# A change to a kernel

A Trainium2 kernel in Tile. Each change is traced through the code before it is run; then its result is given, and at the end why.

## The inputs

From the reference program:

~~~python
D_MODEL = 1024
BATCH = 1
SEQ = 512
DEPTH = 1
NSA_HEADS = 8
NSA_KV_GROUPS = 2
NSA_HEAD_DIM = 64
NSA_WIDTH = NSA_HEADS * NSA_HEAD_DIM
NSA_KV_WIDTH = NSA_KV_GROUPS * NSA_HEAD_DIM
CMP_LEN = 32
CMP_STRIDE = 16
CMP_HIDDEN = 256
SEL_BLOCK = 64
SEL_TOPN = 16
WINDOW = 512
Q_BLOCK = 128
ROPE_THETA = 500000.0
ROPE_DIM = NSA_HEAD_DIM // 4
RET_HEADS = 4
RET_QK_DIM = 128
RET_V_DIM = 256
RET_QK_WIDTH = RET_HEADS * RET_QK_DIM
RET_V_WIDTH = RET_HEADS * RET_V_DIM
RET_CHUNK = 128
RET_ROPE_BASE = 10000.0
RMS_EPS = 1e-6
GN_EPS = 1e-6
PROJ_SIZES = (
    NSA_WIDTH,
    NSA_KV_WIDTH,
    NSA_KV_WIDTH,
    NSA_KV_WIDTH,
    NSA_KV_WIDTH,
    NSA_KV_WIDTH,
    NSA_KV_WIDTH,
    NSA_HEADS * 3,
    NSA_WIDTH,
    RET_QK_WIDTH,
    RET_QK_WIDTH,
    RET_V_WIDTH,
    RET_V_WIDTH,
    D_MODEL,
    D_MODEL,
)
PROJ_TOTAL = sum(PROJ_SIZES)
kernel_name = "hybrid_nsa_retention_gated_block"
_drawn_inputs = setup_inputs
def setup_inputs(seed: int = 0) -> dict:
    key = jax.random.key(seed)
    ks = jax.random.split(key, 16)
    f32 = jnp.float32
    nrm = lambda k, shape, fan_in: jax.random.normal(k, shape, f32) * (fan_in ** -0.5)
    cmp_in = CMP_LEN * NSA_HEAD_DIM
    return {
        "x": jax.random.normal(ks[0], (BATCH, SEQ, D_MODEL), f32),
        "norm_pre": 1.0 + 0.05 * jax.random.normal(ks[1], (D_MODEL,), f32),
        "w_in": nrm(ks[2], (D_MODEL, PROJ_TOTAL), D_MODEL),
        "b_nsa_gate": 0.1 * jax.random.normal(ks[3], (NSA_HEADS * 3,), f32),
        "cmp_pe_k": 0.02 * jax.random.normal(ks[4], (CMP_LEN, NSA_HEAD_DIM), f32),
        "cmp_w1_k": nrm(ks[5], (cmp_in, CMP_HIDDEN), cmp_in),
        "cmp_w2_k": nrm(ks[6], (CMP_HIDDEN, NSA_HEAD_DIM), CMP_HIDDEN),
        "cmp_pe_v": 0.02 * jax.random.normal(ks[7], (CMP_LEN, NSA_HEAD_DIM), f32),
        "cmp_w1_v": nrm(ks[8], (cmp_in, CMP_HIDDEN), cmp_in),
        "cmp_w2_v": nrm(ks[9], (CMP_HIDDEN, NSA_HEAD_DIM), CMP_HIDDEN),
        "w_nsa_o": nrm(ks[10], (NSA_WIDTH, D_MODEL), NSA_WIDTH),
        "w_ret_o": nrm(ks[11], (RET_V_WIDTH, D_MODEL), RET_V_WIDTH),
        "w_out": nrm(ks[12], (D_MODEL, D_MODEL), D_MODEL),
        "norm_post": 1.0 + 0.05 * jax.random.normal(ks[13], (D_MODEL,), f32),
    }
def setup_inputs(seed=0):
    import zlib
    import numpy as np
    out = dict(_drawn_inputs(seed))
    spreads = {}
    factors = {'b_nsa_gate': 8.0, 'cmp_pe_k': 64.0, 'cmp_pe_v': 8.0}
    for name, (base, spread) in spreads.items():
        noise = np.random.default_rng([zlib.crc32(name.encode()), seed]).standard_normal(out[name].shape)
        drawn = base * np.exp(spread * noise) if base else spread * noise
        out[name] = __import__('jax').numpy.asarray(drawn.astype(out[name].dtype))
    for name, factor in factors.items():
        out[name] = (out[name] * factor).astype(out[name].dtype)
    return out
~~~

## The kernel

This version passes the check below. Parts that the changes do not touch are left out, as marked.

~~~python
from contextlib import ExitStack
import numpy as np
import concourse.bass as bass
import concourse.tile as tile
from concourse import mybir
from concourse._compat import with_exitstack
from concourse.masks import make_identity
FT = mybir.dt.float32
FR = mybir.dt.float32r
BF = mybir.dt.bfloat16
AF = mybir.ActivationFunctionType
OP = mybir.AluOpType
AX = mybir.AxisListType
PSUM = bass.MemoryType.PSUM
P = 128
SEQ, D = 512, 1024
NT = SEQ // P
KD = D // P
NEG = -3.0e38
GH = [1.0 - 2.0 ** (-5.0 - h) for h in range(4)]
C_Q, C_A, C_C, C_Z = 0, 512, 1024, 1304
C_QR, C_KR, C_VR, C_ZR, C_MA, C_MB = 1816, 2328, 2840, 3864, 4888, 5912
NR, NW = 4, 9
PLAN = (("Z", 0), ("MA", 0), ("ZR", 0), ("QK", 0), ("VR", 0), ("ZR", 1), ("QK", 1), ("VR", 1),
        ("MB", 0), ("NO", 0), ("RO", 0), ("MA", 1), ("MB", 1), ("NO", 1), ("RO", 1))
MAIN = 9
LAG, PE_LAG = 55.0, 60.0
TAIL = {"act": 110.0, "dve": 82.0, "pool": 45.0}
MARGIN = 50.0
SOON = 2
ISSUE = 8.0
SLACK = 700.0
WAKE = 7
DVE_BIAS = 400
class Order:
    def __init__(self):
        self.now = 0.0
        self.eng = {"act": 0.0, "dve": 0.0, "pool": 0.0, "dma": 0.0}
        self.ring = 500.0
        self.flying = [0.0] * 8
        self.port = 0.0
        self.after = 0.0
        self.cos, self.n = [], 0
        self.flags = set()
    def spawn(self, gen, prio):
        self.cos.append([prio, self.n, 0.0, gen])
        self.n += 1
    def need(self, *names):
        return lambda: all(n in self.flags for n in names)
    def pe(self, cost, r=0.0, after=0.0):
        cost += 0.0 if after else self.after
        self.after = after
        self.now = max(self.now, r + LAG) + cost
        return self.now + 170.0
    def begin(self, e, r=0.0, port=False):
        return max(self.eng[e], r + LAG, self.port if port else 0.0)
    def op(self, e, cost, r=0.0, port=False):
        self.eng[e] = self.begin(e, r, port) + cost + ISSUE
        if port:
            self.port = self.eng[e]
        return self.eng[e] + TAIL[e]
    def dma(self, nbytes, r=0.0, n=1):
        for _ in range(n):
            self.ring = max(self.ring, r + LAG, self.flying.pop(0) + LAG) + 475
            self.eng["dma"] = max(self.eng["dma"], self.ring + 625) + nbytes / n / 380.0
            self.flying.append(self.eng["dma"] + 910)
        return self.eng["dma"] + 910
    def run(self):
        while self.cos:
            best = None
            for c in sorted(self.cos, key=lambda c: (c[0]() if callable(c[0]) else c[0], c[1])):
                w, e = c[2] if isinstance(c[2], tuple) else (c[2], None)
                if callable(w):
                    if not w():
                        continue
                    w = 0.0
                w += LAG + (0.0 if c[0] == MAIN else MARGIN)
                if e:
                    w = max(w, self.eng[e] - SLACK)
                if w <= self.now:
                    best = c
                    break
                if best is None or w < best_w:
                    best, best_w = c, w
            assert best is not None, f"nothing can be issued {[c[3].__name__ for c in self.cos]} {sorted(self.flags)}"
            if isinstance(best[2], tuple):
                self.now = max(self.now, best[2][0] + LAG, self.eng[best[2][1]] - SLACK)
            elif not callable(best[2]):
                self.now = max(self.now, best[2] + LAG)
            try:
                best[2] = next(best[3])
                if best[2] is None:
                    best[2] = 0.0
            except StopIteration:
                self.cos.remove(best)
class Ring:
    def __init__(self, items, lag=0.0):
        self.free, self.lag = [(0.0, x) for x in items], lag
    def get(self):
        while not self.free:
            yield lambda: bool(self.free)
        r, x = self.free.pop(0)
        yield r + self.lag
        return x
    def put(self, x, r=0.0):
        self.free.append((r, x))
@with_exitstack
def block_kernel(ctx: ExitStack, tc, x, xT, x0s, ws, small, w2s, norm_post, rope_r, dmask, out):
    nc = tc.nc
    V, S, G, T, DMA = nc.vector, nc.scalar, nc.gpsimd, nc.tensor, nc.sync
    sp = ctx.enter_context(tc.tile_pool(name="small", bufs=1))
    cp = ctx.enter_context(tc.tile_pool(name="const", bufs=1))
    cp.tile([P, 48], FT, name="pad")
    wp = ctx.enter_context(tc.tile_pool(name="wts", bufs=1))
    hp_ = ctx.enter_context(tc.tile_pool(name="hT", bufs=1))
    bp = ctx.enter_context(tc.tile_pool(name="big", bufs=1))
    rp = ctx.enter_context(tc.tile_pool(name="raw", bufs=1))
    ep = ctx.enter_context(tc.tile_pool(name="end", bufs=1))
    pp = ctx.enter_context(tc.tile_pool(name="ps", bufs=1, space=PSUM))
    ctx.enter_context(tc.manual_schedule())
    arena_f = bp.tile([P, 42 * 256], FT, name="arena_f")
    arena_r = bp.tile([P, 70 * 256], FR, name="arena_r")
    def at(kb, n, dt=FT):
        o = int(kb * 256)
        return (arena_r if dt == FR else arena_f)[:, o:o + n]
    def f(ap):
        return ap.bitcast(FT)
    banks = [pp.tile([P, 512], FT, name=f"bank{i}") for i in range(8)]
    ACC, PS, PT, PO = (Ring(b, PE_LAG) for b in (banks[0:2], banks[2:4], banks[4:6], banks[6:8]))
    od = Order()
    def size(a):
        n = 1
        for k in a.shape[1:]:
            n *= k
        return n
    def far(a):
        return a.space == PSUM
    def near(*aps):
        return not any(far(a) for a in aps)
    def act_ns(o, i, k=0):
        return 0.833 * size(o) + (51 if far(i) else 93) + 93 * k
    def copy_ns(o, i, k=0):
        return (1.042 if far(i) else 0.521) * size(o) + 69 + 61 * k
    def lazy(*vals):
        return sum(v is not None and not isinstance(v, (int, float)) for v in vals)
    def act(o, i, func=AF.Copy, r=0.0, **kw):
        S.activation(o, i, func, **kw)
        return od.op("act", act_ns(o, i, lazy(kw.get("bias"), kw.get("scale"))) + (95 if "accum_out" in kw else 0), r)
    def cp_any(o, i, r=0.0):
        cd = copy_ns(o, i)
        if od.begin("act", r) + act_ns(o, i) <= od.begin("dve", r, near(i)) + cd + DVE_BIAS:
            return act(o, i, r=r)
        V.tensor_copy(o, i)
        return od.op("dve", cd, r, near(i))
    def tt(o, a, b, op, r=0.0, e="dve"):
        (V if e == "dve" else G).tensor_tensor(o, a, b, op=op)
        if op == OP.pow:
            return od.op(e, 300 + 164 * size(o), r, True)
        return od.op(e, (1.042 * size(o) + 69) if e == "dve" else (2.36 * size(o) + 77), r, e == "pool" or near(o, a, b))
    def ts(o, a, s1, s2, op0, op1=None, r=0.0):
        if op1 is None:
            V.tensor_scalar(o, a, s1, None, op0=op0)
        else:
            V.tensor_scalar(o, a, s1, s2, op0=op0, op1=op1)
        return od.op("dve", copy_ns(o, a, lazy(s1, s2)), r, near(o, a))
    def stt(o, a, s, b, op0, op1, r=0.0):
        V.scalar_tensor_tensor(o, a, s, b, op0=op0, op1=op1)
        return od.op("dve", 1.042 * size(o) + 69 + 61 * lazy(s), r, near(o, a, b))
    def recip(o, a, r=0.0):
        V.reciprocal(o, a)
        return od.op("dve", 8.3 * size(o) + 66, r)
    def mm(ps, a, b, start, stop, r=0.0, cost=None):
        T.matmul(ps, a, b, start=start, stop=stop)
        return od.pe(cost or (0.4418 * size(b) + 2 if size(b) > 64 else 112 if a.shape[-1] > 64 else 54), r)
    def tr(ps, a, idn, r=0.0):
        T.transpose(ps, a, idn)
        return od.pe(86 if a.dtype == FR else 108, r, 45.0 if a.dtype == FR else 31.0)
    def mm3(ps, ah, al, bh, bl, first, last, r=0.0):
        mm(ps, ah, bh, first, False, r)
        mm(ps, ah, bl, False, False)
        return mm(ps, al, bh, False, last)
    def sub_split(lo, src, hi, r, e="dve"):
        return tt(lo, src, f(hi), OP.subtract, r, e)
    rsrow = bp.tile([P, SEQ], FT, name="rsrow")
    V.memset(rsrow[:, 0:P], 0.0)
    ident = cp.tile([P, P], FT, name="ident")
    make_identity(nc, ident)
    identr = cp.tile([P, P], FR, name="identr")
    V.tensor_copy(identr, ident)
    identp = ep.tile([P, P], FT, name="identp")
    V.tensor_copy(identp.rearrange("p (l c) -> p l c", l=16), ident.rearrange("p (c l) -> p l c", l=16))
    nhalf = cp.tile([P, 4], FT, name="nhalf")
    G.memset(nhalf, -0.5)
    hTh = hp_.tile([P, KD, SEQ], FR, name="hTh")
    hTl = hp_.tile([P, KD, SEQ], FR, name="hTl")
# ... lines 196 to 198 left out
    VS = at(32, 2048, FR).rearrange("p (t b g s c) -> p t b g s c", t=NT, b=2, g=2, s=2)
    Xs = [at(44 + 8 * i, 2048, FR).rearrange("p (l s c) -> p l s c", l=16, s=2) for i in range(2)]
    PHL = Ring([at(o, 1024, FR) for o in (60, 64, 40)])
    PC = Ring([at(68, 512, FR)[0:96]])
# ... lines 203 to 207 left out
    VR = [Ring([(at(o, 512, FR), at(o + 2, 512, FR)) for o in os]) for os in ((12, 8), ())]
    Rh, Rl = at(40, 512, FR), at(42, 512, FR)
    AHL = Ring([(at(60 + 2 * i, 256, FR), at(61 + 2 * i, 256, FR)) for i in range(2)])
    KNHL = Ring([(at(64 + 2 * i, 256, FR), at(65 + 2 * i, 256, FR)) for i in range(2)])
    gah = at(44, 2048, FR).rearrange("p (j c) -> p j c", j=4)
    gal = at(52, 2048, FR).rearrange("p (j c) -> p j c", j=4)
    MO_H = [at((32 if i < 4 else 36) + 2 * i, 512, FR) for i in range(8)]
    MO_L = [at((60 if i < 4 else 44) + 2 * i, 512, FR) for i in range(8)]
# ... lines 216 to 219 left out
    Xv = at(28, 1024).rearrange("p (l g c) -> p l g c", l=16, g=2)
    KD6 = Ring([at(32 + 3 * i, 768) for i in range(2)])
    KD2 = Ring([at(8 + i, 256) for i in range(2)])
    NAT = Ring([bp.tile([P, 512], FT, name=f"nat{i}") for i in range(4)])
    PR = Ring([at(8 + 2 * i, 512) for i in range(8)])
    SMC = Ring([(at(27, 256).rearrange("p (h c) -> p h c", h=8), at(24, 768).rearrange("p (h c) -> p h c", h=8))])
    rtab = at(28, 512)
    zt = [[at((8 if hp else 30) + 2 * t, 512) for t in range(NT)] for hp in range(2)]
    kf = [at(38 + t, 256) for t in range(NT)]
    GB = Ring([at(16 + 2 * i, 512) for i in range(2)])
    AM = Ring([at(24 + i, 256) for i in range(2)])
    Rf = at(26, 512)
    sgs = [bp.tile([P, 512], FT, name=f"sg{i}") for i in range(4)] + [at(o, 512) for o in (30, 32, 34, 36)]
    npost = at(20, D)
    XR = [at(o, D) for o in (0, 4, 24, 0)]
    OT = [at(o, D) for o in (8, 12, 16, 28)]
    loads, off = [], 0
    for pieces in stream_shape():
        loads.append((off, pieces))
        off += P * sum(pieces)
    raws, parts, done = [], [], []
    WC = [tuple(at(44, 4480, FR)[:, (2 * p + i) * 280:(2 * p + i + 1) * 280] for i in range(2)) for p in range(KD)]
    def in_ring(p):
        return min(p, KD) + max(p - 2 * KD, 0)
    hook = {}
    def load_next():
        i = len(raws)
        if i < len(loads):
            raw = rp.tile([P, 1024], FT, name="raw", tag="raw", bufs=NR)
            o, c, r = loads[i][0], 0, parts[2 * (i - NR) + 1][2] if i >= NR else 0.0
            for j, n in enumerate(loads[i][1]):
                DMA.dma_start(raw[:, c:c + n], ws[o:o + P * n].rearrange("(p n) -> p n", p=P))
                e = od.dma(P * n * 4, r)
                o, c = o + P * n, c + n
                if i + j == 0:
                    load_xT(0)
            raws.append((raw, e))
            for fn in hook.get(i, ()):
                fn()
    def used_up(r):
        done.append(r)
    nxt = [0]
    def splitter():
        for i, (_, pieces) in enumerate(loads):
            n = sum(pieces)
            for k in range(2):
                p = 2 * i + k
                own = KD <= p < 2 * KD
                yield lambda: own or in_ring(p) < in_ring(len(done)) + NW
                while len(raws) <= i:
                    yield lambda: len(raws) > i or len(raws) < NR or len(parts) > 2 * (len(raws) - NR) + 1
                    if len(raws) <= i:
                        load_next()
                r = max(raws[i][1], done[-1] if done and not own else 0.0)
                yield r, "act"
                m = n // 2
                src = raws[i][0][:, k * m:(k + 1) * m]
                if own:
                    hi, lo = WC[p - KD]
                else:
                    hi = wp.tile([P, 512], FR, name="whi", tag="whi", bufs=NW)
                    lo = wp.tile([P, 512], FR, name="wlo", tag="wlo", bufs=NW)
                vh, vl = hi[:, :m], lo[:, :m]
                if p:
                    e = cp_any(vh, src, r)
                else:
                    V.tensor_copy(vh, src)
                    e = od.op("dve", copy_ns(vh, src), r, True)
                od.spawn(split_lo(p, hi, lo, src, vh, vl, e), rank(p))
                nxt[0] = p + 1
                yield
    def split_lo(p, hi, lo, src, vh, vl, r):
        yield lambda: rank(p)() == 0 or od.eng["dve"] <= od.now + SLACK
        yield r
        r = sub_split(vl, src, vh, r)
        yield lambda: len(parts) == p
        parts.append((hi, lo, r))
        if p % 2 and len(raws) <= p // 2 + NR:
            load_next()
    used, wanted = [0], [0]
    def rank(p):
        return lambda: 0 if p <= wanted[0] + SOON else 4
    class Block:
        def __init__(self, nk, n):
            self.base, self.nk, self.n = used[0], nk, n
            used[0] += nk
        def views(self, kt):
            hi, lo, r = parts[self.base + kt]
            return hi[:, :self.n], lo[:, :self.n], r
        def ready(self, kt):
            i = self.base + kt
            wanted[0] = max(wanted[0], i)
            return parts[i][2] + PE_LAG if i < len(parts) else (lambda: i < len(parts))
    def nat(blk, t, n, last, lh=None, ll=None, c0=0, wait=None):
        ps = yield from ACC.get()
        lh = lh or (lambda kt: hTh[:, kt, t * P:(t + 1) * P])
        ll = ll or (lambda kt: hTl[:, kt, t * P:(t + 1) * P])
        for kt in range(blk.nk):
            if wait:
                yield from wait(kt)
            yield blk.ready(kt)
            yield blk.ready(kt)
# ... lines 322 to 326 left out
        return ps, e
    def tra(blk, j, last, mh, ml):
        ps = yield from ACC.get()
        for kt in range(blk.nk):
            yield blk.ready(kt)
            wh, wl, r = blk.views(kt)
            c = slice(j * P, (j + 1) * P)
            mm(ps, wh[:, c], mh(kt), kt == 0, False, r)
            mm(ps, wh[:, c], ml(kt), False, False)
            e = mm(ps, wl[:, c], mh(kt), False, kt == blk.nk - 1)
            if last:
                used_up(e)
        return ps, e
    hT_of = (lambda kt: hTh[:, kt, :]), (lambda kt: hTl[:, kt, :])
    x0 = ep.tile([P, KD + 256], FT, name="x0")
    gp = x0[:, 0:KD]
    cst = cp.tile([P, NT * 32 + 24 + 32], FT, name="cst")
    ss = cp.tile([P, NT], FT, name="ss")
    rs3 = cp.tile([P, 3, NT], FT, name="rs3")
    xTr, hready = [0.0] * KD, [0.0] * KD
    xr_, rsr, rwr = {}, [0.0], [0.0]
    def load_xT(k):
        c0 = 0 if k else 256
        DMA.dma_start(xTf[k][:, c0:], xT[k * P:(k + 1) * P, c0:])
        xTr[k] = od.dma(P * (SEQ - c0) * 4)
    def load_x(t):
        r = max(hready[0:2]) if t == NT - 1 else 0.0
        DMA.dma_start(xt[t], x[t * P:(t + 1) * P, :])
        xr_[t] = od.dma(P * D * 4, r)
    def h_split():
        for k in range(KD):
            yield lambda: xTr[k] > 0
            for c, v in h_parts(k):
                yield xTr[k], "act"
                e = act(hTh[:, k, c], v, r=xTr[k], scale=gp[:, k:k + 1])
            od.spawn(h_low(k, e), 0)
    def h_parts(k):
        return ((slice(0, 256), x0[:, KD:KD + 256]), (slice(256, 512), xTf[0][:, 256:512])) if k == 0 else ((slice(0, 512), xTf[k]),)
    def h_low(k, e):
        for c, v in h_parts(k):
            yield e, "dve"
            hready[k] = stt(hTl[:, k, c], v, gp[:, k:k + 1], f(hTh[:, k, c]), OP.mult, OP.subtract, e)
        od.flags.add(f"h{k}")
    def norms():
        for t in range(NT):
            yield lambda: t in xr_
            yield xr_[t], "act"
            e = act(xt[t], xt[t], AF.Square, scale=1.0 / 32.0, accum_out=ss[:, t:t + 1], r=xr_[t])
        yield e, "dve"
        e = ts(ss, ss, 1e-6, None, OP.add, r=e)
        e = tt(rs3[:, 0, :], ss, nhalf, OP.pow, e, "pool")
        yield e, "dve"
        ts(rs3[:, 1, :], rs3[:, 0, :], -0.125, None, OP.mult, r=e)
        rsr[0] = ts(rs3[:, 2, :], rs3[:, 0, :], 0.5, None, OP.mult, r=e)
        od.flags.add("rs")
        yield e + 20000.0
        ps = yield from PT.get()
        for t in range(NT):
            e = tr(ps[:, t * P:(t + 1) * P], rs3[:, 0, t:t + 1].broadcast_to([P, P]), ident, rsr[0])
        yield e, "act"
        rwr[0] = act(rsrow, ps, r=e)
        PT.put(ps, rwr[0])
        od.flags.add("rsrow")
    def rs(t, i=0):
        return rs3[:, i, t:t + 1]
    maskp = cp.tile([P, 512], FT, name="maskp")
    cmask = cp.tile([P, NT, 32], FT, name="cmask")
    ropen = cst[:, 0:NT * 32].rearrange("p (t c) -> p t c", t=NT)
    bg = cst[:, NT * 32:NT * 32 + 24]
    gate = cp.tile([P, NT, 24], FT, name="gate")
    kc = cp.tile([P, 2, 2, 32], FR, name="kc")
    vcs = cp.tile([96, 2, 2, 64], FR, name="vcs")
# ... lines 399 to 401 left out
    def dup(a, n=2):
        return a.unsqueeze(1).broadcast_to([P, n, a.shape[-1]])
# ... lines 404 to 407 left out
        t1, t2 = (at(41 + 0.5 * i, n * 16).rearrange(pat, **kw) for i in range(2))
        def bc(a):
            c = a.shape[-1]
            for _ in shape:
                a = a.unsqueeze(1)
            return a.broadcast_to([P, *shape, c])
        ix = (slice(None),) * (1 + len(shape))
        lo, hi, al = ix + (slice(0, 8),), ix + (slice(8, 16),), ix + (slice(0, 16),)
# ... lines 416 to 419 left out
    def doubled(kn, a, b, kd, r):
        n = (b - a) // 64
        V.tensor_copy(kd.rearrange("p (a r c) -> p a r c", a=n, r=2),
                      kn[:, a:b].rearrange("p (a c) -> p a c", c=64).unsqueeze(2).broadcast_to([P, n, 2, 64]))
        return od.op("dve", 0.53 * n * P + 70, r, True)
    def keysT(kd, off, br, t, r):
        ps = yield from PT.get()
        yield r + PE_LAG
# ... lines 428 to 437 left out
    def vals(src, br, t, r):
        for g in range(2):
            sv = src[:, g * 64:(g + 1) * 64]
            e = act(VS[:, t, br, g, g, :], sv, r=r)
            e = sub_split(VS[:, t, br, g, 1 - g, :], sv, VS[:, t, br, g, g, :], e)
        return e
# ... lines 444 to 489 left out
    def tail_z(j, ps, e):
        yield od.need("rsrow")
        th = yield from NAT.get()
        yield max(e, rwr[0]), "dve"
        e = tt(szn[:, j, :], ps, rsrow, OP.mult, e)
        ACC.put(ps, e)
        yield e, "act"
        e = act(th, szn[:, j, :], AF.Tanh, r=e, scale=0.5)
        yield e, "dve"
        e = stt(szn[:, j, :], th, 1.0, szn[:, j, :], OP.add, OP.mult, e)
        NAT.put(th, e)
        od.flags.add(f"Z{j}")
    def gates():
        yield od.need("C0", "C1", "C2", "C3")
        e = act(gate, gate, AF.Tanh, scale=0.5)
        yield e, "dve"
        ts(gate, gate, 0.25, 0.25, OP.mult, OP.add, e)
        od.flags.add("gate")
    def x_split(i):
        X, xs = (Xk, Xv)[i], Xs[i]
        yield od.need("A0", "A1", "A2", "A3", "edges")
        v = X.rearrange("p l g c -> p l (g c)")
        e = act(xs[:, :, 0, :], v)
        yield e, "dve"
        xr[i] = sub_split(xs[:, :, 1, :], v, xs[:, :, 0, :], e)
        od.flags.add(f"xs{i}")
        if "xs0" in od.flags and "xs1" in od.flags:
            load_rtab(0, max(xr))
# ... lines 518 to 521 left out
        blk = Block(8, 512)
# ... lines 523 to 613 left out
    avs = {}
    def av(t, g, st, mv, r):
        a = avs[t, g]
        e = mm(a["po"], st, mv, a["n"] == 0, a["n"] == a["total"] - 1, r)
        a["n"] += 1
        a["e"] = e
        return e
    def att_cmp(t):
# ... lines 622 to 633 left out
        mx = sp.tile([P, 8], FT, name="mx", tag="mx", bufs=2)
# ... lines 635 to 641 left out
        zc = sp.tile([P, 8], FT, name="zc", tag="zc", bufs=2)
# ... lines 643 to 666 left out
    def att_head(t, g, brs, j, slot):
# ... lines 668 to 676 left out
        stat = sp.tile([P, 6], FT, name="stat", tag="stat", bufs=12)
# ... lines 678 to 738 left out
    def att_unit(t, g, brs, slots):
        yield lambda: all("r" in s for s in slots)
        todo = [(br, b, kt) for b, br in enumerate(brs) for kt in range(t + 1)]
        for i, (br, b, kt) in enumerate(todo):
            od.spawn(att_block(t, g, br, b, kt, slots, i == len(todo) - 1), 2)
    def att_out():
        for t, g in ((t, g) for t in reversed(range(NT)) for g in range(2)):
            yield lambda: (t, g) in avs
            a = avs[t, g]
            po = yield from PO.get()
            a["po"] = po
            od.spawn(att_sum(t, g, po), 1)
# ... lines 751 to 755 left out
        low = yield from NAT.get()
# ... lines 757 to 766 left out
        if all(n in od.flags for n in ATT):
# ... lines 768 to 774 left out
    ATT = tuple(f"att{t}{g}" for t in range(NT) for g in range(2))
# ... lines 776 to 780 left out
        sg = yield from NAT.get()
# ... lines 782 to 791 left out
    def load_rtab(i, r):
        rtr[0] = od.dma(P * 2048, r)
        DMA.dma_start(rtab, rope_r[i // 4, i % 4 * P:(i % 4 + 1) * P, :])
# ... lines 795 to 798 left out
        t1 = yield from NAT.get()
        t2 = yield from NAT.get()
# ... lines 801 to 829 left out
    def ret(hp, t, ps, e):
# ... lines 831 to 872 left out
        ea = e
# ... lines 874 to 895 left out
        mv = sp.tile([P, 2, 2], FT, name="mv", tag="mv", bufs=2)
        rv = sp.tile([P, 2], FT, name="rv", tag="rv", bufs=2)
        for a in range(2):
            st = sp.tile([P, 6], FT, name="st", tag="st", bufs=4)
# ... lines 900 to 910 left out
        yield od.need(f"zr{hp}{t}")
        yield max(e, zr[t]), "dve"
        e = tt(gb, gb, zt[hp][t], OP.mult, e)
        pt = yield from PT.get()
        yield e + PE_LAG
        for a in range(4):
            e = tr(pt[:, a * P:(a + 1) * P], gb[:, a * P:(a + 1) * P], ident)
        GB.put(gb, e)
        yield e, "act"
        v = pt.rearrange("p (a c) -> p a c", a=4)
        sl = (slice(None), slice(hp * 4, hp * 4 + 4), slice(t * P, (t + 1) * P))
        e = act(gbh[sl], v, r=e)
        yield e, "dve"
        e = sub_split(gbl[sl], v, gbh[sl], e)
        PT.put(pt, e)
        gbr[0] = e
        od.flags.add(f"ret{hp}{t}")
    gbr = [0.0]
    def ret_state(hp, t, pr, e):
# ... lines 930 to 932 left out
        else:
            for a in range(2):
                c = slice(a * 256, (a + 1) * 256)
                e = stt(Rf[:, c], Rf[:, c], float(np.float32(GH[hp * 2 + a] ** 128)), pr[:, c], OP.mult, OP.add, e)
        PS.put(pr, e)
        yield e, "act"
        e = act(Rh, Rf, r=e)
        yield e, "dve"
        rr[0] = sub_split(Rl, Rf, Rh, e)
        od.flags.add(f"retR{hp}{t}")
    RETA = tuple(f"ret{hp}{t}" for hp in range(2) for t in range(NT))
    def tail_m(half, i, ps, e):
        if half == 0 and i >= 4:
            yield od.need(f"ret0{i - 4}")
        if half == 1:
            yield od.need(*[f"mg{k}" for k in range(4)])
        yield e, "dve"
        e = tt(sgs[i], ps, rsrow, OP.mult, e)
        ACC.put(ps, e)
        yield e, "act"
        e = act(sgs[i], sgs[i], AF.Tanh, r=e, scale=0.5)
        sgr[i] = e
        od.flags.add(f"sg{half}{i}")
    sgr = [0.0] * 8
    def ga_split():
        yield od.need(*RETA)
        for j in range(4):
            e = act(gah[:, j, :], szn[:, j, :])
            yield e, "pool"
            gar[0] = sub_split(gal[:, j, :], szn[:, j, :], gah[:, j, :], e)
        od.flags.add("ga")
        for t in range(2):
            DMA.dma_start(XR[t], x[t * P:(t + 1) * P, :])
        DMA.dma_start(XR[2], x[2 * P:3 * P, :])
        DMA.dma_start(npost, norm_post.rearrange("(o n) -> o n", o=1).broadcast_to([P, D]))
    gar = [0.0]
    def tail_ya(half, ft, ps, e):
        yield od.need(f"sg{half}{ft}")
        yield max(e, sgr[ft]), "dve"
        e = stt(sgs[ft], sgs[ft], 1.0, ps, OP.add, OP.mult, e)
        ACC.put(ps, e)
        od.flags.add(f"ya{half}{ft}")
    def tail_yb(half, ft, ps, e):
        yield od.need(f"ya{half}{ft}", f"sg{half}{4 + ft}")
        yield max(e, sgr[4 + ft]), "dve"
        e = stt(sgs[4 + ft], sgs[4 + ft], 1.0, ps, OP.add, OP.mult, e)
        ACC.put(ps, e)
        e = tt(sgs[ft], sgs[ft], sgs[4 + ft], OP.add, e)
        yield e, "act"
        k = half * 4 + ft
        e = act(MO_H[k], sgs[ft], r=e)
        yield e, "dve"
        mor[k] = sub_split(MO_L[k], sgs[ft], MO_H[k], e)
        od.flags.add(f"mg{k}")
    mor = [0.0] * 8
    ss2 = cp.tile([P, NT, 3], FT, name="ss2")
    def tail_o(t, i, c0, n, ps, e):
        hc = slice(c0, c0 + n)
        end = c0 + n == D
        sq = yield from NAT.get()
        yield e, "act"
        ea = act(sq[:, :n], ps[:, :n], AF.Square, r=e, scale=1.0 / 32.0, accum_out=ss2[:, t, i:i + 1])
        NAT.put(sq, ea)
        yield ea, "dve"
        if i:
            e = ts(ss2[:, t, i:i + 1], ss2[:, t, i:i + 1], ss2[:, t, i - 1:i], 4e-6 if i == 1 else 0.0,
                   OP.add, OP.add, ea)
        if end:
            r2 = sp.tile([P, 1], FT, name="rr", tag="rr", bufs=4)
            er = tt(r2, ss2[:, t, i:i + 1], nhalf[:, 0:1], OP.pow, e, "pool")
        e = tt(OT[t][:, hc], ps[:, :n], npost[:, hc], OP.mult, ea)
        ACC.put(ps, e)
        if not end:
            return
        if t == NT - 1:
            yield od.need("xr3")
        yield er, "dve"
        e = er
        for a, b in ((0, 512), (512, D)) if t < NT - 1 else ((0, 384), (384, 768), (768, D)):
            e = stt(OT[t][:, a:b], OT[t][:, a:b], r2, XR[t][:, a:b], OP.mult, OP.add, e)
            DMA.dma_start(out[t * P:(t + 1) * P, a:b], OT[t][:, a:b])
        if t == 0:
            DMA.dma_start(XR[3], x[3 * P:4 * P, :])
            od.flags.add("xr3")
    def masks():
        G.memset(maskp, 0.0)
        G.affine_select(out=maskp[:, 384:512], in_=maskp[:, 384:512], compare_op=OP.is_ge, fill=-NEG, base=0,
                        pattern=[[-1, P]], channel_multiplier=1)
        G.memset(cmask, 0.0)
        G.affine_select(out=cmask, in_=cmask, compare_op=OP.is_ge, fill=NEG, base=-31,
                        pattern=[[P, NT], [-16, 32]], channel_multiplier=1)
        for g in range(2):
            G.tensor_copy(vcs[:, g, 1 - g, :], maskp[0:96, 0:64])
    def edges():
        yield 16000.0
        for X in (Xk, Xv):
            G.memset(X[64:128, :, :, 31:32], 0.0)
            od.op("pool", 65)
        od.flags.add("edges")
    def const_loads():
        DMA.dma_start(cst, small)
        constr["rope"] = od.dma(P * 736)
        DMA.dma_start(at(38, 512), w2s)
        od.dma(P * 2048)
        od.flags.add("const")
    constr = {}
    def main():
        blk = Block(8, 512)
        acc = []
        for ring in (PS, PS, PO, PO):
            acc.append((ring, (yield from ring.get())))
        for k in range(KD):
            yield lambda: xTr[k] > 0
            yield xTr[k] + 1000.0
            yield blk.ready(k)
            yield blk.ready(k)
            wh, wl, r = blk.views(k)
            for i, (lh, w) in enumerate(((hTh, wh), (hTl, wh), (hTh, wl))):
                for t in range(NT):
                    if i == 1 and t == 0:
                        yield od.need(f"h{k}")
                        yield hready[k] + PE_LAG
                    e = mm(acc[t][1], lh[:, k, t * P:(t + 1) * P], w, k + i == 0, k + i == KD + 1, r)
                    if k == KD - 1 and i == 2:
                        od.spawn(tail_a(t, acc[t][1], e, acc[t][0]), 1)
                yield
            used_up(e)
        blk = Block(8, 280)
        for t in range(NT):
            ps, e = yield from nat(blk, t, 280, t == NT - 1)
            od.spawn(tail_c(t, ps, e), 1)
        for i in range(2):
            od.spawn(x_split(i), 1)
        od.spawn(gates(), 1)
        blk = Block(8, 512)
        od.spawn(attention(), 3)
        for t in reversed(range(NT)):
            ps, e = yield from nat(blk, t, 512, t == 0)
            od.spawn(tail_q(t, ps, e), 1)
        for i in range(2):
            yield from hidden(i)
        for name, i in PLAN:
            if name in ("NO", "RO"):
                blk = Block(4 if name == "NO" else 8, 512)
                xh, xl = (gah, gal) if name == "NO" else (gbh, gbl)
                if name == "NO":
                    yield od.need("ga")
                yield (gar if name == "NO" else gbr)[0] + PE_LAG
                for ft in range(4):
                    ps, e = yield from tra(blk, ft, ft == 3, lambda kt: xh[:, kt, :], lambda kt: xl[:, kt, :])
                    od.spawn((tail_ya if name == "NO" else tail_yb)(i, ft, ps, e), 1)
                continue
            blk = Block(8, 512)
            for t in range(NT):
                if name in ("Z", "MA", "MB"):
                    ps, e = yield from tra(blk, t, t == 3, *hT_of)
                    od.spawn(tail_z(t, ps, e) if name == "Z" else tail_m(i, t + 4 * (name == "MB"), ps, e), 1)
                else:
                    ps, e = yield from nat(blk, t, 512, t == NT - 1)
                    od.spawn({"ZR": tail_zr, "QK": tail_qk, "VR": ret}[name](i, t, ps, e), 1)
            if (name, i) == ("VR", 1):
                od.spawn(ga_split(), 1)
        def merged(kt):
            yield od.need(f"mg{kt}")
            yield mor[kt] + PE_LAG
        for half in range(2):
            blk = Block(8, 512)
            for t in range(NT):
                c = slice(t * P, (t + 1) * P)
                n = 256 if half and t == NT - 1 else 512
                for j in range(512 // n):
                    ps, e = yield from nat(blk, t, n, t == NT - 1 and (j + 1) * n == 512,
                                           lambda kt: MO_H[kt][:, c], lambda kt: MO_L[kt][:, c], j * n, merged)
                    od.spawn(tail_o(t, half + j, half * 512 + j * n, n, ps, e), 1)
    hook[0] = [lambda: load_xT(1), lambda: load_xT(2)]
    hook[1] = [lambda: load_xT(3), lambda: load_xT(4)]
# ... lines 1109 to 1113 left out
    load_next()
    S.activation(ss[:, 0:1], nhalf[:, 0:1], AF.Square)
    masks()
    for _ in range(WAKE):
        T.matmul(banks[0][:, 0:P], rsrow[:, 0:P], rsrow[:, 0:P], start=True, stop=True)
    for i in range(1, NR):
        load_next()
    od.now = 3000.0
    od.spawn(h_split(), 0)
    od.spawn(norms(), 1)
    od.spawn(splitter(), lambda: rank(nxt[0])())
    od.spawn(edges(), 1)
    od.spawn(main(), MAIN)
    od.run()
def _tables():
    f32 = np.float32
    pos = np.arange(SEQ, dtype=f32)
    inv = (1.0 / (f32(500000.0) ** (np.arange(0, 16, 2, dtype=f32) / f32(16)))).astype(f32)
    ang = (pos[:, None] * inv[None, :]).astype(f32).astype(np.float64)
    c, s = np.cos(ang), np.sin(ang)
    rope_n = np.concatenate([c, c, -s, s], axis=1).astype(f32)
    inv = (1.0 / (f32(10000.0) ** np.linspace(0.0, 1.0, 64, dtype=f32))).astype(f32)
    ang = (pos[:, None] * inv[None, :]).astype(f32).astype(np.float64)
    c, s = np.cos(ang), np.sin(ang)
    i = np.arange(SEQ) % P
    rope_r = np.zeros((2, SEQ, 2, 4, 64), f32)
    dmask = np.zeros((4, P, P), f32)
    n = np.arange(P)
    for h in range(4):
        g = GH[h]
        hp, a = h // 2, h % 2
        qd = g ** (i + 1.0)
        kd = g ** (127.0 - i) * 128 ** -0.5
        for si, tb in enumerate((c, s)):
            rope_r[hp, :, si, a, :] = tb * qd[:, None]
            rope_r[hp, :, si, 2 + a, :] = tb * kd[:, None]
        dmask[h] = np.where(n[None, :] >= n[:, None], g ** -128.0, 0.0)
    return rope_n, rope_r.reshape(2, SEQ, 512), dmask
def stream_shape():
    yield [512, 512]
    yield from [[1024]] * 3
    yield from [[560]] * 4
    yield from [[1024]] * (4 + 8)
    for name, _ in PLAN:
        yield from [[1024]] * (2 if name == "NO" else 4)
    yield from [[1024]] * 8
def stream(a):
    w_in, w_out = np.asarray(a["w_in"]), np.asarray(a["w_out"])
    cols = lambda c0, n=512: w_in[:, c0:c0 + n]
    pair = lambda w: list(w.reshape(-1, 2, P, w.shape[1]).transpose(0, 2, 1, 3).reshape(-1, P, 2 * w.shape[1]))
    def block(name, i):
        if name == "Z":
            return pair(cols(C_Z).reshape(D, 2, 4, 64).transpose(0, 2, 1, 3).reshape(D, 512))
        if name == "QK":
            return pair(np.concatenate([cols(C_QR + i * 256, 256), cols(C_KR + i * 256, 256)], axis=1))
        if name == "NO":
            w = np.asarray(a["w_nsa_o"])[:, i * 512:(i + 1) * 512].reshape(2, 4, 64, 512)
            return pair(w.transpose(1, 0, 2, 3).reshape(512, 512))
        if name == "RO":
            return pair(np.asarray(a["w_ret_o"])[:, i * 512:(i + 1) * 512])
        return pair(cols({"ZR": C_ZR, "VR": C_VR, "MA": C_MA, "MB": C_MB}[name] + i * 512))
    first = pair(cols(C_A))
    out = [first[0][:, 0:512], first[0][:, 512:1024]] + first[1:] + pair(cols(C_C, 280)) + pair(cols(C_Q))
    for n in ("k", "v"):
        w1 = np.asarray(a[f"cmp_w1_{n}"]).reshape(2, 4, 4, 64, 256)
        out += list(w1.transpose(1, 0, 3, 2, 4).reshape(4, P, 1024))
    for name, i in PLAN:
        out += block(name, i)
    for half in range(2):
        out += pair(w_out[:, half * 512:(half + 1) * 512])
    return np.concatenate([o.reshape(-1) for o in out])
def kernel(**inputs):
    import concourse.bacc as bacc
    from concourse.bass_utils import run_bass_kernel_spmd
    nc = bacc.Bacc("TRN2", target_bir_lowering=False, num_devices=1, dynamic_dma_scratch_size=512)
    arrays, args = {}, []
    def add(name, a):
        a = np.ascontiguousarray(a)
        arrays[f"in_{name}_dram"] = a
        args.append(nc.dram_tensor(f"in_{name}_dram", a.shape, mybir.dt.from_np(a.dtype), kind="ExternalInput").ap())
    x = np.asarray(inputs["x"]).reshape(SEQ, D)
    add("x", x)
    add("xT", x.T)
    add("x0", np.concatenate([np.asarray(inputs["norm_pre"]).reshape(KD, P).T, x.T[0:P, 0:256]], axis=1))
    rope_n, rope_r, dmask = _tables()
    add("stream", stream(inputs))
    pes = [np.asarray(inputs[f"cmp_pe_{n}"]).reshape(2, 16, 64).transpose(0, 2, 1).reshape(P, 16) for n in "kv"]
    add("small", np.concatenate([rope_n.reshape(NT, P, 32).transpose(1, 0, 2).reshape(P, NT * 32),
                                 np.tile(np.asarray(inputs["b_nsa_gate"]).reshape(1, 24), (P, 1)), *pes], axis=1))
    w2 = [np.asarray(inputs[f"cmp_w2_{n}"]).reshape(2, P, 64).transpose(1, 0, 2) for n in "kv"]
    add("w2", np.concatenate([np.repeat(w[:, :, None, :], 2, axis=2).reshape(P, 256) for w in w2], axis=1))
    add("norm_post", np.asarray(inputs["norm_post"]))
    add("rope_r", rope_r)
    add("dmask", dmask)
    args.append(nc.dram_tensor("out_0_dram", (SEQ, D), FT, kind="ExternalOutput").ap())
    with tile.TileContext(nc) as tc:
        block_kernel(tc, *args)
    r = run_bass_kernel_spmd(nc, [arrays], core_ids=[0])
    return r.results[0]["out_0_dram"].reshape(1, SEQ, D)
~~~

## The check

Each version is built for the chip and then run in the instruction-level simulator with its race detector on. The run must end, and the outputs must be finite and agree with the reference within bounds. A version can fail by a data race, a semaphore race, a deadlock, NaN or inf, wrong values, a read of memory that it has not written, or a refusal by the build. The simulator fills memory that was never written with NaN and refuses most reads of bytes that still belong to an earlier tile. Tile gives a tile its slot at its first write; tiles of one tag take their slots in the order in which the code first writes them, while other ready work may be reordered; a deadlock over slots is found when the kernel is built. The race detector takes semaphore waits and drains, with what follows from them, as order. Queue order serves between TensorE's matmuls and transposes, except in the row-tile case below; on another engine it does not order a compute instruction's write after an earlier compute instruction's read, whatever the distance. It also counts as data races, when nothing orders them, two engines on one PSUM bank and 32-partition quadrant, reads included; two matmuls from different row tiles of one tiling mode into one bank and quadrant; and two Pool instructions in which different Q7 cores both read or both write the same 16 partitions, the cores being counted from each operand's start partition. A wait on an engine's compute instruction covers its earlier compute instructions. Most reads of SBUF or PSUM bytes last written under another tensor's name are refused, padding included.

## Change 1, to the kernel above

~~~diff
--- before.py
+++ after.py
@@ -22,7 +22,8 @@
 C_QR, C_KR, C_VR, C_ZR, C_MA, C_MB = 1816, 2328, 2840, 3864, 4888, 5912
 NR, NW = 4, 9
 PLAN = (("Z", 0), ("MA", 0), ("ZR", 0), ("QK", 0), ("VR", 0), ("ZR", 1), ("QK", 1), ("VR", 1),
-        ("MB", 0), ("NO", 0), ("RO", 0), ("MA", 1), ("MB", 1), ("NO", 1), ("RO", 1))
+        ("MB", 0), ("NO", 0), ("RO", 0), ("MA", 1), ("NO", 1), ("MB", 1), ("RO", 1))
+SEVEN = (("MA", 1), ("MB", 1))
 MAIN = 9
 LAG, PE_LAG = 55.0, 60.0
 TAIL = {"act": 110.0, "dve": 82.0, "pool": 45.0}
@@ -31,6 +32,7 @@
 ISSUE = 8.0
 SLACK = 700.0
 WAKE = 7
+T0, TSTEP = 33000.0, 6000.0
 DVE_BIAS = 400
 class Order:
     def __init__(self):
@@ -115,14 +117,19 @@
     hp_ = ctx.enter_context(tc.tile_pool(name="hT", bufs=1))
     bp = ctx.enter_context(tc.tile_pool(name="big", bufs=1))
     rp = ctx.enter_context(tc.tile_pool(name="raw", bufs=1))
+    dp = ctx.enter_context(tc.tile_pool(name="sums", bufs=1, space=bass.MemoryType.DRAM))
     ep = ctx.enter_context(tc.tile_pool(name="end", bufs=1))
     pp = ctx.enter_context(tc.tile_pool(name="ps", bufs=1, space=PSUM))
     ctx.enter_context(tc.manual_schedule())
-    arena_f = bp.tile([P, 42 * 256], FT, name="arena_f")
+    arena_l = bp.tile([P, 28 * 256], FT, name="arena_l", tag="low")
+    arena_f = bp.tile([P, 14 * 256], FT, name="arena_f")
     arena_r = bp.tile([P, 70 * 256], FR, name="arena_r")
     def at(kb, n, dt=FT):
         o = int(kb * 256)
-        return (arena_r if dt == FR else arena_f)[:, o:o + n]
+        if dt == FR:
+            return arena_r[:, o:o + n]
+        assert o >= 28 * 256 or o + n <= 28 * 256
+        return arena_f[:, o - 28 * 256:o - 28 * 256 + n] if o >= 28 * 256 else arena_l[:, o:o + n]
     def f(ap):
         return ap.bitcast(FT)
     banks = [pp.tile([P, 512], FT, name=f"bank{i}") for i in range(8)]
@@ -229,14 +236,39 @@
     GB = Ring([at(16 + 2 * i, 512) for i in range(2)])
     AM = Ring([at(24 + i, 256) for i in range(2)])
     Rf = at(26, 512)
-    sgs = [bp.tile([P, 512], FT, name=f"sg{i}") for i in range(4)] + [at(o, 512) for o in (30, 32, 34, 36)]
-    npost = at(20, D)
-    XR = [at(o, D) for o in (0, 4, 24, 0)]
-    OT = [at(o, D) for o in (8, 12, 16, 28)]
+    sgw = [bp.tile([P, 2048], FT, name="sg"), at(30, 2048)]
+    sgs = [sgw[i // 4][:, i % 4 * 512:(i % 4 + 1) * 512] for i in range(8)]
+    XH = Ring([at(o, 512) for o in (28, 38, 40)])
+    SH, low = [], [arena_l]
+    def sum_tiles():
+        low[0] = t = bp.tile([P, 28 * 256], FR, name="sums", tag="low")
+        v = [t[:, i * 1024:(i + 1) * 1024] for i in range(7)] + [at(40, 1024, FR)]
+        v = [a.rearrange("p (k c) -> p k c", k=4) for a in v]
+        SH.extend(zip(v[0::2], v[1::2]))
+    XR, OT = [], []
     loads, off = [], 0
+    sums = []
     for pieces in stream_shape():
+        if pieces == "seven":
+            b11, b12, b21, b22 = (ws[off + i * P * 1024:off + (i + 1) * P * 1024].rearrange("(p n) -> p n", p=P)
+                                  for i in range(4))
+            t1, t2, t3, t4 = (dp.tile([P, 1040], FT, name=f"t{len(sums)}{i}")[:, 0:1024] for i in range(4))
+            sums.append(((t1, b11), (t3, b12), (t2, b11), (t4, b21), (t1, b12), (t3, b22), (t2, t3), (t4, t2)))
+            loads.extend((a, [1024]) for a in (b11, b21, t2, t3, t1, t4, b22))
+            off += 4 * P * 1024
+            continue
         loads.append((off, pieces))
         off += P * sum(pieces)
+    def weight_sums():
+        for n in range(8):
+            for i, block in enumerate(sums):
+                yield T0 + TSTEP * (n * len(sums) + i)
+                o, a = block[n]
+                if n < 4:
+                    G.dma_start(o, a)
+                else:
+                    G.dma_start(o, a, accum_op=OP.add)
+                od.op("pool", 900.0)
     raws, parts, done = [], [], []
     WC = [tuple(at(44, 4480, FR)[:, (2 * p + i) * 280:(2 * p + i + 1) * 280] for i in range(2)) for p in range(KD)]
     def in_ring(p):
@@ -248,9 +280,13 @@
             raw = rp.tile([P, 1024], FT, name="raw", tag="raw", bufs=NR)
             o, c, r = loads[i][0], 0, parts[2 * (i - NR) + 1][2] if i >= NR else 0.0
             for j, n in enumerate(loads[i][1]):
-                DMA.dma_start(raw[:, c:c + n], ws[o:o + P * n].rearrange("(p n) -> p n", p=P))
+                if isinstance(o, int):
+                    DMA.dma_start(raw[:, c:c + n], ws[o:o + P * n].rearrange("(p n) -> p n", p=P))
+                    o += P * n
+                else:
+                    DMA.dma_start(raw, o)
                 e = od.dma(P * n * 4, r)
-                o, c = o + P * n, c + n
+                c += n
                 if i + j == 0:
                     load_xT(0)
             raws.append((raw, e))
@@ -954,6 +990,138 @@
         sgr[i] = e
         od.flags.add(f"sg{half}{i}")
     sgr = [0.0] * 8
+    def end_loads():
+        t = bp.tile([P, 28 * 256], FT, name="ends", tag="low")
+        XR.extend(t[:, o * 256:o * 256 + D] for o in (0, 4, 24, 0))
+        OT.extend([*(t[:, o * 256:o * 256 + D] for o in (8, 12, 16)), at(28, D)])
+        XR.append(t[:, 20 * 256:20 * 256 + D])
+        for t in range(2):
+            DMA.dma_start(XR[t], x[t * P:(t + 1) * P, :])
+        DMA.dma_start(XR[2], x[2 * P:3 * P, :])
+        DMA.dma_start(XR[4], norm_post.rearrange("(o n) -> o n", o=1).broadcast_to([P, D]))
+    shr = [0.0] * 4
+    def h_sums():
+        yield od.need("ga", *RETA)
+        sum_tiles()
+        for k in range(4):
+            xs = []
+            for i in range(2):
+                xs.append((yield from XH.get()))
+                DMA.dma_start(xs[i], xT[(4 * i + k) * P:(4 * i + k + 1) * P, :])
+                e = od.dma(P * 2048, 0.0)
+            od.spawn(h_sum(k, xs, e), 1)
+    def h_sum(k, xs, r):
+        yield r, "act"
+        for i in range(2):
+            e = act(xs[i], xs[i], r=r, scale=gp[:, 4 * i + k:4 * i + k + 1])
+        a = yield from NAT.get()
+        b = yield from NAT.get()
+        yield e, "dve"
+        tmp = (a[:, 0:256], a[:, 256:512], b[:, 0:256], b[:, 256:512])
+        a11, a21, a12, a22 = (xs[i // 2][:, i % 2 * 256:(i % 2 + 1) * 256] for i in range(4))
+        e2 = tt(tmp[2], a22, a21, OP.subtract, e)
+        e0 = stt(tmp[0], tmp[2], -1.0, a11, OP.mult, OP.subtract, e2)
+        e1 = tt(tmp[1], a11, a21, OP.subtract, e)
+        e3 = stt(tmp[3], tmp[0], -1.0, a12, OP.mult, OP.subtract, e0)
+        for i, e in enumerate((e0, e1, e2, e3)):
+            hi, lo = SH[i]
+            e = act(hi[:, k, :], tmp[i], r=e)
+            yield e, "dve"
+            e = sub_split(lo[:, k, :], tmp[i], hi[:, k, :], e)
+        NAT.put(a, e)
+        NAT.put(b, e)
+        for i in range(2):
+            XH.put(xs[i], e3)
+        shr[k] = e
+        od.flags.add(f"sh{k}")
+    def product(blk, n, mh, ml, wait):
+        ps = yield from ACC.get()
+        for p in range(2):
+            if wait:
+                yield od.need(*[f"sh{k}" for k in range(2 * p, 2 * p + 2)])
+                yield max(shr[2 * p:2 * p + 2]) + PE_LAG
+            yield blk.ready(2 * n + p)
+            yield blk.ready(2 * n + p)
+            wh, wl, r = blk.views(2 * n + p)
+            for k in range(2 * p, 2 * p + 2):
+                for m in range(2):
+                    c = slice(k % 2 * 256 + m * P, k % 2 * 256 + (m + 1) * P)
+                    o = ps[:, m * 256:(m + 1) * 256]
+                    mm(o, wh[:, c], mh[:, k, :], k + m == 0, False, r)
+                    mm(o, wh[:, c], ml[:, k, :], False, False)
+                    e = mm(o, wl[:, c], mh[:, k, :], False, k + m == 4)
+            used_up(e)
+        return ps, e
+    def seven(name, half):
+        blk = Block(14, 512)
+        lo, hi = slice(0, 4), slice(4, 8)
+        h = lambda k, c: (hTh[:, k, c], hTl[:, k, c])
+        ops = ((h(lo, slice(0, 256)), 0), (h(hi, slice(0, 256)), 0), (0, 1), (1, 1), (2, 1), (h(hi, slice(256, 512)), 0), (3, 1))
+        st = {"off": 4 * (name == "MB"), "half": half}
+        for n, (m, summed) in enumerate(ops):
+            if summed:
+                yield od.need("sh0")
+            mh, ml = SH[m] if summed else m
+            ps, e = yield from product(blk, n, mh, ml, summed)
+            od.spawn(seven_end(st, n, ps, e), 1)
+    def seven_end(st, n, ps, e):
+        yield lambda: st.get("done", 0) == n
+        v = ps.rearrange("p (m c) -> p m c", m=2)
+        if n == 0:
+            st["u"] = yield from NAT.get()
+            yield e, "act"
+            st["ur"] = act(st["u"], ps, r=e)
+            ACC.put(ps, st["ur"])
+            st["done"] = n + 1
+            return
+        yield od.need(*[f"mg{k}" for k in range(4)])
+        if n == 3:
+            st["w"] = yield from NAT.get()
+        yield max(e, st["ur"], st.get("wr", 0.0)), "dve"
+        u, w = st["u"], st.get("w")
+        uv = u.rearrange("p (m c) -> p m c", m=2)
+        r = max(e, st["ur"])
+        def gate_of(i, j, b, r):
+            sg = sgw[st["off"] // 4].rearrange("p (f c) -> p f c", f=4)[:, 2 * j:2 * j + 2, i * 256:(i + 1) * 256]
+            return sg, tt(sg, v, b.rearrange("p (m c) -> p m c", m=2), OP.add, r)
+        sg = None
+        if n == 1:
+            sg, e = gate_of(0, 0, u, r)
+            at_ = (0, 0)
+        elif n == 2:
+            st["ur"] = e = tt(u, ps, u, OP.add, r)
+        elif n == 3:
+            st["wr"] = e = tt(w, ps, u, OP.add, r)
+        elif n == 4:
+            sg, e = gate_of(1, 1, w, max(r, st["wr"]))
+            st["ur"] = tt(u, ps, u, OP.add, r)
+            at_ = (1, 1)
+        elif n == 5:
+            sg, e = gate_of(1, 0, w, max(e, st["wr"]))
+            NAT.put(w, e)
+            at_ = (1, 0)
+        else:
+            sg, e = gate_of(0, 1, u, r)
+            NAT.put(u, e)
+            at_ = (0, 1)
+        ACC.put(ps, max(e, st["ur"]) if n == 4 else e)
+        st["done"] = n + 1
+        if sg is None:
+            return
+        i, j = at_
+        yield e, "dve"
+        rv = rsrow[:, i * 256:(i + 1) * 256].unsqueeze(1).broadcast_to([P, 2, 256])
+        e = stt(sg, sg, -1.0, rv, OP.mult, OP.mult, e) if j else tt(sg, sg, rv, OP.mult, e)
+        yield e, "act"
+        e = act(sg, sg, AF.Tanh, r=e, scale=0.5)
+        for m in range(2):
+            sgr[st["off"] + 2 * j + m] = max(e, sgr[st["off"] + 2 * j + m] if ("half", j) in st else 0.0)
+        if ("half", j) in st:
+            for m in range(2):
+                od.flags.add(f"sg{st['half']}{st['off'] + 2 * j + m}")
+        st["half", j] = True
+        if st["off"] and n == 6:
+            end_loads()
     def ga_split():
         yield od.need(*RETA)
         for j in range(4):
@@ -961,10 +1129,7 @@
             yield e, "pool"
             gar[0] = sub_split(gal[:, j, :], szn[:, j, :], gah[:, j, :], e)
         od.flags.add("ga")
-        for t in range(2):
-            DMA.dma_start(XR[t], x[t * P:(t + 1) * P, :])
-        DMA.dma_start(XR[2], x[2 * P:3 * P, :])
-        DMA.dma_start(npost, norm_post.rearrange("(o n) -> o n", o=1).broadcast_to([P, D]))
+        od.flags.add("ga")
     gar = [0.0]
     def tail_ya(half, ft, ps, e):
         yield od.need(f"sg{half}{ft}")
@@ -1000,7 +1165,7 @@
         if end:
             r2 = sp.tile([P, 1], FT, name="rr", tag="rr", bufs=4)
             er = tt(r2, ss2[:, t, i:i + 1], nhalf[:, 0:1], OP.pow, e, "pool")
-        e = tt(OT[t][:, hc], ps[:, :n], npost[:, hc], OP.mult, ea)
+        e = tt(OT[t][:, hc], ps[:, :n], XR[4][:, hc], OP.mult, ea)
         ACC.put(ps, e)
         if not end:
             return
@@ -1082,6 +1247,9 @@
                     ps, e = yield from tra(blk, ft, ft == 3, lambda kt: xh[:, kt, :], lambda kt: xl[:, kt, :])
                     od.spawn((tail_ya if name == "NO" else tail_yb)(i, ft, ps, e), 1)
                 continue
+            if (name, i) in SEVEN:
+                yield from seven(name, i)
+                continue
             blk = Block(8, 512)
             for t in range(NT):
                 if name in ("Z", "MA", "MB"):
@@ -1092,6 +1260,7 @@
                     od.spawn({"ZR": tail_zr, "QK": tail_qk, "VR": ret}[name](i, t, ps, e), 1)
             if (name, i) == ("VR", 1):
                 od.spawn(ga_split(), 1)
+                od.spawn(h_sums(), 1)
         def merged(kt):
             yield od.need(f"mg{kt}")
             yield mor[kt] + PE_LAG
@@ -1123,6 +1292,7 @@
     od.spawn(norms(), 1)
     od.spawn(splitter(), lambda: rank(nxt[0])())
     od.spawn(edges(), 1)
+    od.spawn(weight_sums(), 1)
     od.spawn(main(), MAIN)
     od.run()
 def _tables():
@@ -1154,8 +1324,8 @@
     yield from [[1024]] * 3
     yield from [[560]] * 4
     yield from [[1024]] * (4 + 8)
-    for name, _ in PLAN:
-        yield from [[1024]] * (2 if name == "NO" else 4)
+    for b in PLAN:
+        yield from ["seven"] if b in SEVEN else [[1024]] * (2 if b[0] == "NO" else 4)
     yield from [[1024]] * 8
 def stream(a):
     w_in, w_out = np.asarray(a["w_in"]), np.asarray(a["w_out"])
@@ -1178,6 +1348,10 @@
         w1 = np.asarray(a[f"cmp_w1_{n}"]).reshape(2, 4, 4, 64, 256)
         out += list(w1.transpose(1, 0, 3, 2, 4).reshape(4, P, 1024))
     for name, i in PLAN:
+        if (name, i) in SEVEN:
+            w = cols({"MA": C_MA, "MB": C_MB}[name] + i * 512).reshape(2, 4, P, 2, 256)
+            out += [w[r, :, :, c].transpose(1, 0, 2) for r in range(2) for c in range(2)]
+            continue
         out += block(name, i)
     for half in range(2):
         out += pair(w_out[:, half * 512:(half + 1) * 512])
~~~

### Trace

1. Inventory, in diff order.
- PLAN moves ("NO",1) ahead of ("MB",1). SEVEN names MA1 and MB1. T0 and TSTEP are added.
- A DRAM pool "sums" is added. The 42 KiB arena_f becomes arena_l (28 KiB, tag "low") plus arena_f (14 KiB), and `at` asserts that no view crosses 28.
- sgs become slices of sgw. XH, SH and `sum_tiles` are new. XR and OT start empty.
- Loads gain "seven": 4 stream blocks, 4 DRAM tiles, 7 loads. `weight_sums` issues 16 Pool DMAs.
- `load_next` accepts an AP.
- New functions: end_loads, h_sums, h_sum, product, seven, seven_end.
- ga_split loses its loads, and tail_o reads XR[4]. main, stream and stream_shape follow.

2. Space. 28 + 14 = 42 KiB, as before. The "sg" tile is 2048 floats against four of 512. "sums" and "ends" are 28*256 elements each and share the "low" slot. SBUF growth is nil.

3. Views across 28. SMC 24..27, AM 24..26, Rf 26..28, PR 8..24, zt[1] 8..16, Xv 28..32, sgw[1] 30..38 (offset 512, end 2560 of 3584) and OT[3] 28..32 all stay on one side. The definitions of Xk, xt, xTf and szn are left out, so the assert cannot be checked for them.

4. Stream layout. `w` is [r, k, P, c, 256], and `w[r,:,:,c].transpose(1,0,2)` gives P x 4 x 256, in order b11, b12, b21, b22. The kernel slices four runs of P*1024 in that order and advances `off` by 4*P*1024. Seven loads make 14 parts, which matches `Block(14, 512)`. Part 2n+p holds k = 2p and 2p+1, and `c = k % 2 * 256 + m * P` ends at 512 for k=3, m=1.

5. Weight sums. For n=0..3: t1=b11, t3=b12, t2=b11, t4=b21. For n=4..7: t1+=b12, t3+=b22, t2+=t3, t4+=t2. The results are t1=b11+b12, t3=b12+b22, t2=b11+b12+b22, t4=all four. Every accumulate finds its destination written first. Accumulation during DMA belongs to the GpSimd path according to the Trainium skill's DMA page, and these are G.dma_start with no cast.
The same page warns that an accumulate beside another access of the same bytes loses data unless the earlier semaphore is awaited. Here each t is a tile from `dp`, written and read under its own name, so the framework records t3's accumulate before t2's read of it and places the waits.

6. Could a load of t2 be written into the program before its sums? Pair n, i is issued at 33000+6000*(2n+i). The last is 123000, and MA1's t4 is at 117000. Before MA1 main issues A, C, Q and hidden, then nine full blocks. One block is 8*3*4 matmuls of about 228 ns, near 22 µs, so MA1 starts near 300 µs. Loads lead by NR=4 raws and NW=9 parts, a few tens of µs. The sums come well before.

7. Pool descriptors with `dynamic_dma_scratch_size=512`. Each DMA has 128 rows of 4096 B, and the 1040 pitch keeps destination rows apart. On the write side that is 8 data descriptors plus one per engine, 144 B at 16 B each, which fits if 512 is bytes per partition. The exact builder rule is not shown, so a small risk remains.

8. Algebra. xs[0] is k half 0 and xs[1] is half 1, so the four slices are a11, a21, a12, a22 (token half, k half). tmp2=a22-a21; tmp0=a21-a22-a11; tmp1=a11-a21; tmp3=-tmp0-a12=a11+a22-a21-a12.
The operands per load are b11:a11, b21:a12, t2:tmp0, t3:tmp1, t1:tmp2, t4:a22, b22:tmp3.
Check output (1,0): P0+P2+P3+P5. The activation of b11 is a11+tmp0+tmp1+a22 = a21. That of b12 is tmp0+tmp1+a22 = 0, b22 is the same, and b21 is a22. Correct.
Output (0,1): P0+P2+P4+P6. b11: a11+tmp0+tmp2=0. b12: tmp0+tmp2=-a11. b22: tmp0+tmp2+tmp3 = -a12 after tmp3 = -tmp0-a12 and tmp0+tmp2=-a11: -a11+a11+a22-a21-a12, which leaves a22-a21-a12.

9. That last coefficient looked wrong, so it is redone. tmp3 multiplies b22 alone, and t1 has no b22, so tmp2 must not enter. The b22 coefficient is tmp0+tmp3 = -a12. The column is negated throughout, and `-1.0` for j=1 undoes it. Output (1,1): P0+P2+P3+P4. b11: a21+tmp2-a22=0. b12: tmp0+tmp1+tmp2=-a21. b22: tmp0+tmp1=-a22. Correct, negated.

10. seven_end. n=0 u=P0; n=1 (0,0); n=2 u+=P2; n=3 w=P3+u; n=4 (1,1) from w, then u+=P4; n=5 (1,0) from w; n=6 (0,1) from u. `st["done"] == n` holds this order. Each DVE operation takes one PSUM input. The sg view picks feature tiles 2j..2j+1 and tokens i*256, and rsrow is sliced alike.

11. PSUM bits in `product`. start is true only for k=0, m=0, and m=1 first writes columns 256..511 without it. The Trainium skill's PSUM page says first_mm clears the bits of the whole 2 KiB bank over the written quadrants, so m=1 finds clear bits and overwrites. Stop falls at k=3, m=1.

12. Slot "low". `sums` is first written after `od.need("ga", *RETA)`. ga follows the last szn read, and ret13 is flagged after GB.put. No printed arena_l access follows, since XR and OT moved. `ret` and attention are partly left out. `ends` is created when MB's n=6 tail finishes, after all its SH matmuls are issued. Could tail_o index empty XR? It needs mg4..7, hence sg16 and sg17, which need n=6, and end_loads runs with no yield after the flags.

13. SH[3]'s low half is arena_r 40..44, formerly Rh and Rl. RETA covers their last use, and MO_H covers 32..40 and 44..52. XH at 28, 38 and 40 replaces rtab and kf, also after RETA.

14. Rings. XH has 3 items at 2 per h_sum, so h_sum runs one at a time. NAT has 4: u plus a and b fit, and w is asked only for n=3, whose product needed sh0..sh3. Tails n>=1 wait on mg0..3, which RO0's already issued tails raise without a new ACC bank. NO1 needs sg10..13 from MA1, and RO1 needs sg14..17 from MB1, before it in PLAN. No cycle appears.

15. Weighing. Algebra, counts, flags and release order close. The riskiest new access is the sync-queue load of the accumulated DRAM tiles, closed by `yield T0 + TSTEP * (n * len(sums) + i)` and the tile bookkeeping. The residue is the small descriptor scratch and the unseen views. The forecast is a pass.

Verdict before the run: it passes the check (chance of passing: 77 in 100).

### Result

The version passed the check. It also gave the right result on a Trainium2 chip.

## Why change 1 passed

A near version was refused by the build:

~~~text
ValueError: DMA of tensor t00_115 needs 512 descriptors, 33 per DMA engine including its semaphore entry when spread over all 16 engines; the Pool's descriptor ring holds 30 data descriptors plus one semaphore entry per engine, so at most 480 data descriptors in all. One descriptor moves the last dimension of the access pattern, a run of 256 element(s) of 4 bytes, and the other dimensions repeat it 512 times in total (access pattern [[256, 512], [1, 256]]). Split this dma_start into several smaller ones (along the last dimension for a long row, along the first for many rows).
  line 1383, in kernel: with tile.TileContext(nc) as tc:
~~~

From that version to this one:

~~~diff
--- before.py
+++ after.py
@@ -253,5 +253,5 @@
             b11, b12, b21, b22 = (ws[off + i * P * 1024:off + (i + 1) * P * 1024].rearrange("(p n) -> p n", p=P)
                                   for i in range(4))
-            t1, t2, t3, t4 = (dp.tile([P, 1024], FT, name=f"t{len(sums)}{i}") for i in range(4))
+            t1, t2, t3, t4 = (dp.tile([P, 1040], FT, name=f"t{len(sums)}{i}")[:, 0:1024] for i in range(4))
             sums.append(((t1, b11), (t3, b12), (t2, b11), (t4, b21), (t1, b12), (t3, b22), (t2, t3), (t4, t2)))
             loads.extend((a, [1024]) for a in (b11, b21, t2, t3, t1, t4, b22))
@@ -268,5 +268,5 @@
                     G.dma_start(o, a)
                 else:
-                    G.dma_start(o, a, accum_op=OP.add, max_dma_last_dim=1024)
+                    G.dma_start(o, a, accum_op=OP.add)
                 od.op("pool", 900.0)
     raws, parts, done = [], [], []
~~~

The easiest place to break was the descriptor count of the Pool-queue DMAs under `dynamic_dma_scratch_size=512`. The message gives the rule: the ring holds 30 data descriptors plus one semaphore entry per engine, 480 data descriptors in all, and one descriptor moves one run of the last dimension.

Here `dp.tile([P, 1040], FT, name=f"t{len(sums)}{i}")[:, 0:1024]` keeps 128 separate rows, and `G.dma_start(o, a, accum_op=OP.add)` sets no run limit. By that rule each DMA writes 128 runs of 4096 bytes, 8 data entries plus 1 per engine.

The near version had a contiguous `[P, 1024]` tile and `max_dma_last_dim=1024` on the accumulates. Its message shows 512 runs of 256 elements, 1024 bytes each: 32 data entries plus 1 per engine, above 30. The message names tensor `t00_115` but not the instruction. Its run length fits a 1024-byte cap, so the refused DMA is likely the accumulate into t1. Both lines changed together, and neither was run alone.

Order holds too: each sum reaches its DRAM tile through a DMA that Tile tracks, and the accumulates are issued from GpSimd, as the Trainium skill's DMA page requires.

The trace in hindsight. The forecast was right. Step 7 was decisive: it counted 9 entries per engine but left "fits if 512 is bytes per partition" open. The message settles it: 31 entries fit, so 9 do. Step 15 ranked the accumulated-tile loads first and left the scratch as residue.

Step 6, "then nine full blocks": ten 8-deep blocks precede MA1, RO0 included, plus the 4-deep NO0.

Step 8, "a11+tmp0+tmp1+a22 = a21": that sum is a11. t3 holds no b11, so the coefficient is a11+tmp0+a22 = a21. Its "tmp0+tmp2+tmp3 = -a12" is also false; step 9 corrects it to tmp0+tmp3.

Step 3, "SMC 24..27": `at(27, 256)` reaches 28, so the range is 24..28, which still does not cross 28.

Steps 3 and 12 rested partly on left-out lines; the pass settles both for the check.

To carry over. When a kernel adds Pool-queue DMAs with a small descriptor scratch, count at least the contiguous last-dimension runs, after any run-length cap, per engine with the semaphore entry, and compare that with the ring. A padded row pitch or a cap on the last dimension can change the count.
